# A change to a kernel

A Trainium2 kernel in raw Bass. Each change is traced through the code before it is run; then its result is given, and at the end why.

## The inputs

From the reference program:

~~~python
D_MODEL = 1024
BATCH = 1
SEQ = 256
DEPTH = 1
N_META = 16
HEAD_DIM = 64
MIX_WIDTH = D_MODEL
W_A = MIX_WIDTH // 2
W_B = MIX_WIDTH - W_A
N_HEADS_A = W_A // HEAD_DIM
N_HEADS_B = W_B // HEAD_DIM
CONV_A_WIDTH = 3
CONV_B_WIDTH = 31
IN_PROJ_WIDTH = 3 * W_A + 2 * W_B
D_FF = ((8 * D_MODEL // 3 + 255) // 256) * 256
RMS_EPS = 1e-6
LN_EPS = 1e-5
DEPTH_2 = 2
BLOCK = 128
EPS = 1e-6
SB_HEADS = 8
SW_HEADS = 8
SW_KV_HEADS = 2
SW_GROUP = SW_HEADS // SW_KV_HEADS
WINDOW = 128
SB_WIDTH = SB_HEADS * HEAD_DIM
SW_Q_WIDTH = SW_HEADS * HEAD_DIM
SW_KV_WIDTH = SW_KV_HEADS * HEAD_DIM
EVEN_SPLITS = [SB_WIDTH, SB_WIDTH, SB_WIDTH, SW_Q_WIDTH, SW_KV_WIDTH, SW_KV_WIDTH]
EVEN_IN_WIDTH = sum(EVEN_SPLITS)
EVEN_OUT_WIDTH = SB_WIDTH + SW_Q_WIDTH
REL_BUCKETS = 32
REL_MAX_DIST = 128
MLA_HEADS = 16
MLA_NOPE_DIM = 64
MLA_ROPE_DIM = 32
MLA_V_DIM = 64
MLA_Q_RANK = 384
MLA_KV_RANK = 256
MLA_DOWN_WIDTH = MLA_Q_RANK + MLA_KV_RANK + MLA_ROPE_DIM
ROPE_THETA = 10000.0
def setup_inputs(seed=0):
    out = dict(first_inputs(seed))
    for name, value in second_inputs(seed + 1).items():
        if name != "x":
            out[name + "_2"] = value
    return out
def setup_inputs(seed=0):
    import zlib
    import numpy as np
    out = dict(_drawn_inputs(seed))
    spreads = {}
    factors = {'conv_b_bias': 2.803,
     'ln_b_bias': 5.278,
     'attn_norm_2': 6.967,
     'ffn_norm_2': 4.388,
     'even_sinks_2': 8.0,
     'mla_q_norm_2': 8.0,
     'mla_kv_norm_2': 8.0,
     'final_norm_2': 2.839}
    for name, (base, spread) in spreads.items():
        noise = np.random.default_rng([zlib.crc32(name.encode()), seed]).standard_normal(out[name].shape)
        drawn = base * np.exp(spread * noise) if base else spread * noise
        out[name] = __import__('jax').numpy.asarray(drawn.astype(out[name].dtype))
    for name, factor in factors.items():
        out[name] = (out[name] * factor).astype(out[name].dtype)
    return out
~~~

## The kernel

This version passes the check below. Parts that the changes do not touch are left out, as marked.

~~~python
from contextlib import ExitStack
import concourse.bass as bass
import concourse.mybir as mybir
import numpy as np
from concourse.alu_op_type import AluOpType as ALU
F32, F32R, I32 = mybir.dt.float32, mybir.dt.float32r, mybir.dt.int32
ACT = mybir.ActivationFunctionType
P = 128
D = 1024
KT = D // P
T = 256
NB = T // P
META = 16
TM = T + META
WA = 512
CT = WA // P
# ... lines 17 to 20 left out
HD = 64
NH = 8
MH = 16
QR, KVR, RD = 384, 256, 32
# ... lines 25 to 29 left out
TAPS_PE = 15
SLOT_COLS = QR // P * UQ
R = 4
# ... lines 33 to 68 left out
def constants():
# ... lines 70 to 77 left out
    half = RD // 2
    freqs = np.power(np.float32(10000.0), -np.arange(half, dtype=np.float32) / np.float32(half))
    c[:, C_FR] = freqs[i % half]
    c[:, C_SG] = np.where(i % RD < half, -1.0, 1.0)
# ... lines 82 to 91 left out
def build(nc, a, out):
    ctx = ExitStack()
    with ctx:
# ... lines 95 to 101 left out
        x0f = sb("x0", [P, 2 * KT * TM], F32R)
        x1f = sb("x1", [P, 2 * KT * T], F32R)
        xi = x0f[:, :].rearrange("p (k a t) -> p k a t", a=2, t=TM)
        x0, x1 = (w_[:, 0:2 * KT * T].rearrange("p (k a t) -> p k a t", a=2, t=T) for w_ in (x0f, x1f))
# ... lines 106 to 117 left out
        oner = sb("oner", [P, P], F32R)
# ... lines 119 to 133 left out
        bank = [ctx.enter_context(nc.psum_tensor(f"bank{i}", [P, 512], F32)) for i in range(8)]
# ... lines 135 to 154 left out
        MQ, MK, MQR, MKR = 0, 8 * T, 16 * T, 20 * T
        va_ = [un[:, TM * j:TM * (j + 1)] for j in range(8)]
        b1 = [un[:, 8 * TM + T * j:8 * TM + T * (j + 1)] for j in range(2)]
        g1, u1, sl, pr = ([un[:, 3072 + T * (2 * q + j):3072 + T * (2 * q + j + 1)] for j in range(2)]
                          for q in range(4))
# ... lines 160 to 166 stand in the diff
        ub = un[:, U0:U0 + CT * TM].rearrange("p (c t) -> p c t", t=TM)
        Z0 = U0 + CT * TM
        zb = un[:, Z0:Z0 + CT * T].rearrange("p (c t) -> p c t", t=T)
        g_hi, g_lo = (x1f[:, c_:c_ + 2 * GP].rearrange("p (a n) -> p a n", a=2) for c_ in (2 * CT * T, 2 * CT * T + 2 * GP))
        zsq = un[:, 0:CT * T].rearrange("p (c t) -> p c t", t=T)
# ... lines 172 to 178 left out
        at = [un[:, 3072 + A3 * j:3072 + A3 * (j + 1)] for j in range(8)]
        ident = con[:, C_ID:C_ID + P]
        ones = oner[:, :].bitcast(F32)
# ... lines 182 to 186 left out
        hi_done, lo_done, prod = sem("hi_done"), sem("lo_done"), sem("products_done")
# ... lines 188 to 190 left out
        S = {}
        def g(name):
            if name not in S:
                S[name] = sem(name)
            return S[name]
# ... lines 196 to 209 left out
        def ein_source(j):
# ... lines 211 to 213 left out
            if j < 12:
                half, c0 = (j - 8) % 2, 2 * WA + (j - 8) // 2 * 2 * P
                return tiles_of(w, 4 * half, 4 * half + 4, c0, 2 * P)
# ... lines 217 to 219 left out
        def _(sp):
# ... lines 221 to 247 left out
            def swiglu_stage(f):
                base = SLOT0[f"gu{f}"]
                with sp.Fori(0, FT // 2) as i:
                    for j in range(4):
                        w = (gate, up)[j % 2][f]
                        load(base + 4 * i + j, tiles_of(w, 0, KT, (2 * i + j // 2) * P, P), (base + j) % R)
                base = SLOT0[f"down{f}"]
# ... lines 255 to 279 left out
        def ev(stage, j):
            return EV0[stage] + j + 1
# ... lines 282 to 291 left out
        for n_, c_ in SUMS:
# ... lines 293 to 328 left out
        def stick_banks(i):
            return ((bank[4], bank[5]), (bank[6], bank[0]), (bank[2], bank[3]))[i % 3]
# ... lines 331 to 342 left out
        def value_views(dst, vi, b, slot, par, window):
            half = slice(HD * par, HD * (par + 1))
# ... lines 345 to 368 left out
        def _(pe):
# ... lines 370 to 386 left out
            def spin(n, o):
                for _ in range(n):
                    pe.matmul(o, oner[:, :], spin_x, start=False, stop=False, skip_group_check=True)
# ... lines 390 to 393 left out
            def kt_outer(stage, x, ready, n=T, c0=0, bank_free=None, nt=2, after=None):
# ... lines 395 to 398 left out
                for k in range(KT):
# ... lines 400 to 402 left out
                    for j in range(nt):
# ... lines 404 to 408 left out
                        if k == KT - 1:
                            ins.then_inc(prod, 1)
                if after:
                    after(KT - 1)
            def square_sum(name):
                def add(k):
# ... lines 415 to 420 left out
            def tile8(s, r, t, x, n=T, c0=0, wide=False):
# ... lines 422 to 428 left out
                ins.then_inc(prod, 1)
# ... lines 430 to 439 left out
            def stat_rows(n):
                pe.wait_ge(g("rstd_done"), n + 3)
                for b in range(NB):
                    ins = pe.matmul(bank[7][:, b * P:(b + 1) * P], rstd[:, b:b + 1].broadcast_to([P, P]), ident,
                                    start=b == 0, stop=b == NB - 1, skip_group_check=True)
                ins.then_inc(g("stat_rows_done"), 1)
# ... lines 446 to 494 left out
            for q, (t0, t1) in enumerate(((0, META), (META, META + P), (META + P, TM))):
                w_ = t1 - t0
                ins = pe.matmul(bank[7][:, t0:t1], rstd[0:w_, q:q + 1].broadcast_to([w_, P]), ident[0:w_, 0:w_],
                                start=q == 0, stop=q == 2, skip_group_check=True)
# ... lines 499 to 511 left out
            def out_part(s):
# ... lines 513 to 522 left out
                ins.then_inc(prod, 1)
            def ln_sums(p_):
                for b in range(NB):
                    for i in range(CT):
                        src = zb if p_ == 0 else zsq
                        ins = pe.matmul(bank[7][:, b:b + 1], src[:, i, b * P:(b + 1) * P], onec[:, 0:1],
                                        start=i == 0 and b == 0, stop=i == CT - 1, skip_group_check=True)
                ins.then_inc(g("ln_sum"), 1)
            def ln_rows(factors):
                for b in range(NB):
                    ins = pe.matmul(bank[7][:, b * P:(b + 1) * P], factors[b].broadcast_to([P, P]), ident, start=b == 0,
                                    stop=b == NB - 1, skip_group_check=True)
# ... lines 535 to 552 left out
            def square_stage(ph, x, ready, bank_free):
                stage = PHASE[ph]
                kt_outer(stage, x, ready, bank_free=bank_free)
                sm, c0 = evac_sem(ph)
                s0, t0 = SLOT0[stage], TILE0[stage]
                for j in range(2, 4):
                    pe.wait_ge(bank_free[0], bank_free[1] - 3 + j)
                    tile8(s0 + j, (s0 + j) % R, t0 + j, x, wide=True)
# ... lines 561 to 569 stand in the diff
            def gate_up(f, x, ready, bank_free, n):
                if f == 0:
                    kt_outer("gu0", x, ready, bank_free=bank_free, nt=3, after=square_sum("x0"))
                else:
# ... lines 574 to 581 stand in the diff
                ph = {0: 1, 1: 3, 2: 5}[f]
                s0, t0 = SLOT0[f"down{f}"], TILE0[f"down{f}"]
                sm, c0 = evac_sem(ph)
                def body(i, first):
                    for m in range(4):
                        if first:
# ... lines 588 to 590 left out
                        for c in range(3):
                            pe.wait_ge(lo_done, s0 + 12 * i + 3 * m + c + 1)
                            for k in range(DK[c]):
# ... lines 594 to 596 left out
                                w_ = wt((s0 + 3 * m + c) % R, k * P)
                                if f"down{f}" in WIDE:
                                    ins = mm2(acc(t0 + m, 2 * T), w_, hid[:, kk], kk == 0, kk == FT - 1)
                                else:
                                    ins = mm3(acc(t0 + m), w_, (hid[:, kk, 0], hid[:, kk, 1]), kk == 0, kk == FT - 1)
                            ins.then_inc(prod, 1)
# ... lines 603 to 609 left out
            spin(12, bank[5][:, 0:T])
            stat_sum(0)
            spin(13, bank[5][:, 0:T])
            stat_rows(0)
            spin(16, bank[5][:, 0:T])
            gate_up(0, x0, x_ready(0), (g("sq_done"), SQ0["y0"] + 8), 1)
            down_stage(0)
            spin(9, bank[5][:, 0:T])
            stat_sum(2)
            spin(13, bank[5][:, 0:T])
            stat_rows(2)
            spin(16, bank[5][:, 0:T])
            X = x0
            kt_outer("ein", X, x_ready(1), bank_free=(g("sq_done"), SQ0["y1"] + 8), nt=3, after=square_sum("x1"))
            s0, t0 = SLOT0["ein"], TILE0["ein"]
            for j in range(3, 8):
# ... lines 626 to 630 left out
                if j == 3:
                    stat_rows(3)
            def values(j, stage_slot, t, x, kts, cols, first, last):
# ... lines 634 to 640 left out
                ins.then_inc(prod, 1)
            HALVES = ((0, HD), (HD, 2 * HD))
            def sb_scores(i):
# ... lines 644 to 649 left out
                zs = stick_banks(i)
                q = [[w_[p0:p1, QA + T * i:QA + T * (i + 1)] for w_ in (arh, arl)] for p0, p1 in HALVES]
                for b in (1, 0):
                    kk = [[w_[p0:p1, KA_ + T * i + P * b:KA_ + T * i + P * (b + 1)] for w_ in (arh, arl)]
                          for p0, p1 in HALVES]
                    mm3_pair([z[:, T * (1 - b):T * (2 - b)] for z in zs], kk, q, b == 1, b == 0)
                for z in zs:
                    pe.matmul(z[:, P:T + P], identr[:, :], maskr[:, :].unsqueeze(1).broadcast_to([P, NB, P]),
                              start=False, stop=True, skip_group_check=True).then_inc(g("sb_scores_done"), 1)
            def sb_sums(h):
                pe.wait_ge(g("sp_lo"), h + 1)
                c = stick_banks(h // 2)[h % 2]
                parts = [w_[:, h % 2, :] for w_ in (sph, spl)]
                for x in parts:
                    pe.matmul(c[:, T:A4], trir[:, :], x[:, T:A4], start=False, stop=False, skip_group_check=True)
                for x in parts:
                    pe.matmul(c[:, P:T], trir[:, :], x[:, P:T], start=False, stop=False, skip_group_check=True)
                for x in parts:
                    ins = pe.matmul(c[:, T + P:A4], oner[:, :], x[:, P:T], start=False, stop=True, skip_group_check=True)
                ins.then_inc(g("sb_sums_done"), 1)
# ... lines 670 to 687 left out
            def weighted(n, h, pt, vsl, ready, count, done):
                pe.wait_ge(ready, count)
                o = bank[(7, 1)[(n // 2) % 2]]
                if h % 2 == 0 and n >= 4:
                    pe.wait_ge(g("o_lo"), n // 2 - 1)
                v0, v1 = ([w_[:, b, vsl, :] for w_ in (vh, vl)] for b in range(NB))
                mm3(o[:, 0:T], v0, [x[:, T:A4] for x in pt], h % 2 == 0, False)
                mm3(o[:, P:T], v1, [x[:, P:T] for x in pt], False, h % 2 == 1).then_inc(done, 1)
            pe.wait_ge(g("mats_done"), 4)
            def turn(n, base):
                pe.wait_ge(g("p_done"), 2 * (base + n + 1))
                if n >= 2:
                    pe.wait_ge(g("pt_lo"), base + n - 1)
                elif base == 0:
                    pe.wait_ge(g("w_done"), NH - 1 + n)
                tb = turn_bank(base, n)
                for c in range(3):
                    ins = pe.transpose(tb[:, (c + 1) % 3 * P:((c + 1) % 3 + 1) * P], at[4 + n % 2][:, c * P:(c + 1) * P], ident)
                ins.then_inc(g("turned"), 1)
            def sm_scores(i, base, parts):
                if i >= 2:
                    pe.wait_ge(g("t_done"), 2 * (base + 2 * (i - 1)))
                elif base == 0:
                    pe.wait_ge(g("w_done"), NH - 4 + 2 * i)
# ... lines 712 to 714 left out
                zs = score_banks(base, i)
# ... lines 716 to 722 left out
            def two(c0, p0=0, p1=P):
                return [w_[p0:p1, c0:c0 + T] for w_ in (arh, arl)]
# ... lines 725 to 727 left out
            for t in range(2 * NH + 2):
# ... lines 729 to 736 left out
                if 0 <= t - 3 < NH:
                    h = t - 3
                    if h == 0:
                        pe.wait_ge(g("v_lo"), 4)
                    weighted(h, h, [w_[:, h % 2, :] for w_ in (wph, wpl)], h, g("w_lo"), h + 1, g("sb_pv_done"))
# ... lines 742 to 747 stand in the diff
                    if h == 0:
                        pe.wait_ge(g("v_lo"), 8)
                    vs = NH + 2 * (h // 4) + h % 2
                    weighted(NH + h, h, [w_[:, h % 2, :] for w_ in (wph, wpl)], vs, g("pt_lo"), h + 1, g("sm_pv_done"))
            square_stage(2, x1, lambda k: pe.wait_ge(g("o_lo"), k + 1), (g("pt_lo"), NH))
# ... lines 753 to 759 left out
            stat_rows(SUM_I["x3"])
# ... lines 761 to 768 left out
            ins.then_inc(prod, 1)
            stat_sum(SUM_I["q"])
            s0, t0 = SLOT0["uq"], TILE0["uq"]
            spin(10, bank[5][:, 0:T])
            pe.wait_ge(g("cl_done"), 5)
            pe.wait_ge(g("kr_in"), 1)
            for s in range(4):
                pe.wait_ge(lo_done, s0 + s + 1)
                for u in range(3):
                    n = 3 * s + u
                    if n == 3:
                        stat_rows(SUM_I["q"])
                    elif n == 4:
                        stat_sum(SUM_I["kv"])
                    elif n == 6:
                        stat_rows(SUM_I["kv"])
# ... lines 785 to 788 left out
                    ins.then_inc(prod, 1)
            s0, t0 = SLOT0["ukv"], TILE0["ukv"]
            for s in range(4):
                pe.wait_ge(lo_done, s0 + s + 1)
                for u in range(4):
# ... lines 794 to 808 left out
                    ins.then_inc(prod, 1)
# ... lines 810 to 813 left out
            spin(12, bank[5][:, 0:T])
# ... lines 815 to 817 left out
            for t in range(-2, MH + 2):
                if t == 0:
                    pe.wait_ge(g("v_lo"), 16)
# ... lines 821 to 825 left out
                if t >= 2:
                    h = t - 2
                    weighted(2 * NH + h, h, [w_[:, h % 2, :] for w_ in (wph1, wpl1)], h, g("pt_lo"), NH + h + 1, g("sm_pv_done"))
# ... lines 829 to 832 left out
            for n in range(4):
                b, half = n // 2, n % 2
                for q in range(4):
                    k = 4 * half + q
# ... lines 837 to 842 left out
        def _(po):
# ... lines 844 to 854 left out
            for i in range(CT):
                po.wait_ge(g("ch_in"), 2 * i + 2)
                po.tensor_tensor(ub[:, i, :], va_[i % 2], va_[2 + i % 2], ALU.mult).then_inc(g("U_done"), 1)
                po.wait_ge(g("U_done"), i + 1)
                for k in range(KA):
# ... lines 860 to 868 left out
                    else:
# ... lines 870 to 872 left out
                        po.tensor_tensor(cav[i], cav[i], cterm, ALU.add).then_inc(g("cav_done"), 1)
# ... lines 874 to 888 left out
            for kv in range(2):
                for half in range(2):
                    po.dma_start(kbd[HD * half:HD * (half + 1), kv, :], kbf[HD * kv:HD * (kv + 1), :]).then_inc(g("kbd_landed"), 16)
# ... lines 892 to 898 left out
        def _(act):
# ... lines 900 to 903 left out
            def hi(s):
# ... lines 905 to 907 left out
                if s >= R:
                    act.wait_ge(prod, slot_end(s - R))
# ... lines 910 to 926 left out
            def operand(ph, m, name):
                act.wait_ge(g("res_done"), 8 * ph + m + 1)
                if ph == 5:
                    act.activation(ybuf[:, m, :], res[:, m, :], ACT.Copy, scale=col("final_norm_2", m)).then_inc(g("xg_done"), 1)
                else:
                    gn, g0 = PGAIN[ph]
                    act.activation(OPER[ph][0][:, m, 0:T], res[:, m, :], ACT.Copy, scale=col(gn, g0 + m)).then_inc(g("xh_done"), 1)
                square(name, m, res[:, m, :])
            def phase_product(ph, m):
                b = acc_bank(ph, m)
                if ph < 2:
                    act.wait_ge(prod, ph_tile_event(ph, m))
# ... lines 939 to 943 left out
                    act.activation(ybuf[:, m, :], b, ACT.Copy, scale=col(post, m)).then_inc(g("y_done"), 1)
# ... lines 945 to 969 left out
            def swiglu_steps(f, n):
                s0, e0 = SLOT0[f"gu{f}"], EV0[f"gu{f}"]
                def loop_hi(i, q):
                    s = s0 + q
                    if isinstance(i, int):
                        return hi(s + 4 * i)
                    act.wait_ge(ld[s % R], 16 * i + 16 * (s // R + 1))
                    act.wait_ge(prod, 4 * i + (e0 + q - R + 1))
                    act.copy(whi[:, s % R, 0:D], raw[:, s % R, 0:D]).then_inc(hi_done, 1)
# ... lines 979 to 988 left out
                    act.copy(dst, pr[kk]).then_inc(g("hh_done"), 1)
                def half(i, j):
                    act.wait_ge(prod, 4 * i + (e0 + j + 1))
                    act.copy(tmp[j], halves(TILE0[f"gu{f}"] + j)[1]).then_inc(g("half_copied"), 1)
                def body(i):
# ... lines 994 to 1003 stand in the diff
                    hidden(i, 0)
                    half(i, 3)
                    silu(i, 1)
                    hidden(i, 1)
                body(0)
# ... lines 1009 to 1011 left out
            def x_hi(k):
                act.wait_ge(g("x_turned"), k + 1)
                act.activation(xi[:, k, 0], bank[k][:, 0:TM], ACT.Copy, scale=col("pre_mix_norm", k)).then_inc(g("xt_hi"), 1)
# ... lines 1015 to 1042 left out
            for j in range(20):
# ... lines 1044 to 1063 left out
                if j in DIAG_STEP:
# ... lines 1065 to 1070 left out
                    for q in range(n3 * part, n3 * (part + 1)):
                        d, c_ = (TAPS_PE * (i % 2) + q) * P, q * CT + i
                        act.activation(arh[:, d:d + P], ident, ACT.Copy, scale=cwr[:, c_:c_ + 1].bitcast(F32)).then_inc(g("diag_hi"), 1)
# ... lines 1074 to 1093 left out
            def values(vi, b, ps, slot, event):
                act.wait_ge(prod, event)
                if vi >= 2:
                    act.wait_ge(g("v_lo"), vt_count(vi - 2))
                window = vi in (4, 5)
                n = 2 * HD if window else 4 * HD
                act.activation(vt[vi % 2][:, 0:n], ps[:, 0:n], ACT.Copy, scale=rstd[:, b:b + 1]).then_inc(g("v_in"), 1)
# ... lines 1101 to 1110 left out
            def softplus_tail(t):
                l_ = at[4 + t % 2]
                act.wait_ge(g("l_step"), 3 * t + 1)
                act.activation(l_, l_, ACT.Exp, scale=-1.0).then_inc(g("l_step"), 1)
            def softplus_end(t):
                l_ = at[4 + t % 2]
                act.wait_ge(g("l_step"), 3 * t + 2)
                act.activation(l_, l_, ACT.Ln, bias=1.0).then_inc(g("l_step"), 1)
            def magnitude(t):
                act.wait_ge(g("sb_scores_done"), t + 1)
# ... lines 1121 to 1126 stand in the diff
                if j == 1:
                    factor(SUM_I["x1"], rB[:, 0:T])
                    qk_hi(0)
                    qk_hi(1)
                elif 2 <= j < 8:
                    qk_hi(j)
                elif j in (9, 11):
                    for b in range(NB):
                        vi = j - 9 + b
                        values(vi, b, bank[(t0 + 8 + vi) % 4], 4 * (vi // 2), ev("ein", j))
                elif 12 <= j < 16:
                    qk_hi(j - 4)
                elif j == 17:
                    act.preload_act_table_set("natural_log_exp_and_others")
# ... lines 1141 to 1146 stand in the diff
                act.wait_ge(*pair_ready(pair))
# ... lines 1148 to 1168 stand in the diff
                if t == 2:
                    act.wait_ge(g("kbd_landed"), 64)
                    act.copy(arh[:, KBD:KBD + 2 * T], un[:, 2560:2560 + 2 * T]).then_inc(g("kb_hi"), 1)
            def softmax_step(t, base, heads, part):
                if 2 <= t <= heads + 1:
                    n = t - 2
                    act.wait_ge(g("turned"), base + n + 1)
                    if n >= 2:
                        act.wait_ge(g("sm_pv_done"), base + n - 1)
                    elif base == 0:
                        act.wait_ge(g("sb_pv_done"), NH - 1 + n)
                    else:
                        act.wait_ge(prod, ev("ukv", 15))
                    act.copy(part[:, n % 2, P:A4], turn_bank(base, n)[:, 0:A3]).then_inc(g("pt_hi"), 1)
                if t < heads:
                    act.wait_ge(g("t_done"), 2 * (base + t + 1))
                    if t >= 2:
                        act.wait_ge(g("turned"), base + t - 1)
                    elif base == 0:
                        act.wait_ge(g("sp_lo"), NH - 1 + t)
                    for b, c0, c1 in ((0, 0, P), (1, P, A3)):
                        act.activation(at[4 + t % 2][:, c0:c1], at[t % 2][:, c0:c1], ACT.Exp, scale=-1.0,
                                       bias=st[:, t % 2, b:b + 1],
                                       accum_out=st[:, t % 2, 4 + b:5 + b]).then_inc(g("exp_done"), 1)
                    if base == 0:
                        act.activation(st[:, t % 2, 6:8], st[:, t % 2, 0:2], ACT.Exp,
                                       bias=sinkb[:, t:t + 1]).then_inc(g("exp_done"), 1)
                if t >= 4 and t % 2 == 0:
                    o_hi((base + NH + t - 4) // 2)
# ... lines 1198 to 1207 left out
            for j in range(6):
# ... lines 1209 to 1211 left out
                for c in {1: (0, 1), 2: (2,), 3: (3,), 4: (4,)}.get(j, ()):
                    gn, g0, nm, m = latent(c)
                    act.wait_ge(g("c_in"), c + 1)
                    act.activation(x1h[:, c, :], cbuf[:, c, :], ACT.Copy, scale=col(gn, g0)).then_inc(g("ch_done"), 1)
                    square(nm, m, cbuf[:, c, :])
            factor(SUM_I["q"], rBq)
            def rot_hi(r):
                act.wait_ge(g("rot_done"), r + 1)
                if r == 0:
                    for par in range(2):
                        o = MKR + T * par
                        ins = act.activation(arh[:, o:o + T], rot_buf(0)[0], ACT.Copy, scale=con[:, C_PAR + par:C_PAR + par + 1])
# ... lines 1224 to 1238 left out
            for s in range(4):
# ... lines 1240 to 1244 left out
                for b in range(NB):
                    values(6 + 2 * s + b, b, bank[(t0 + 4 * s + 2 + b) % 4], 4 * s, ev("ukv", 4 * s + 2 + b))
# ... lines 1247 to 1253 left out
            for n in range(4):
                b, half = n // 2, n % 2
                act.wait_ge(g("out_turned"), n + 1)
                act.activation(ybuf_tok(b)[:, 512 * half:512 * (half + 1)], bank[n][:, :], ACT.Copy,
                               scale=rstd[:, b:b + 1]).then_inc(g("final_done"), 1)
        @block.vector
        def _(v):
# ... lines 1261 to 1272 left out
            def add_square(name, m):
# ... lines 1274 to 1277 left out
                if m == 1:
                    if n > 0:
                        v.wait_ge(g("stat_sum_done"), n)
                    v.tensor_tensor(ssq[:, :], sq[:, 0, :], sq[:, 1, :], ALU.add).then_inc(g("ssq_done"), 1)
                else:
                    v.wait_ge(g("ssq_done"), SS0[name] + m - 1)
                    v.tensor_tensor(ssq[:, :], ssq[:, :], sq[:, m % 2, :], ALU.add).then_inc(g("ssq_done"), 1)
            def variance(n):
                v.wait_ge(g("stat_sum_done"), n + 1)
                v.tensor_scalar(var[:, 0:NB], bank[6 if SUMS[n][0] in PE_SUMMED else 7][:, 0:NB], 1.0 / WIDTH[SUMS[n][0]], RMS_EPS, ALU.mult, ALU.add).then_inc(g("var_done"), 1)
            def operand_lo(ph, m):
                gn, g0 = PGAIN[ph]
                v.wait_ge(g("xh_done"), 8 * min(ph, 4) + m + 1)
                v.scalar_tensor_tensor(OPER[ph][1][:, m, 0:T], res[:, m, :], col(gn, g0 + m),
                                       OPER[ph][0][:, m, 0:T].bitcast(F32), ALU.mult, ALU.subtract).then_inc(g("xl_done"), 1)
# ... lines 1293 to 1296 left out
            def phase_product(ph, m):
# ... lines 1298 to 1300 left out
                v.wait_ge(prod, ph_tile_event(ph, m))
                a_, b_ = halves(TILE0[PHASE[ph]] + m)
                v.tensor_tensor(res[:, m, :], res[:, m, :], a_, ALU.add).then_inc(own, 1)
# ... lines 1304 to 1307 left out
                v.tensor_tensor(res[:, m, :], res[:, m, :], b_, ALU.add).then_inc(g("res_done"), 1)
# ... lines 1309 to 1317 left out
            def post_norm(ph):
# ... lines 1319 to 1322 left out
                def scaled(q):
                    ins = v.tensor_tensor(tmp2[q % 2], ybuf[:, 2 * q:2 * q + 2, :], row, ALU.mult)
                    if q < 3:
                        ins.then_inc(g("yt_done"), 1)
                    else:
                        ins.then_inc(g("rB_done"), 1)
                def added(m):
                    q = m // 2
                    if m % 2 == 0 and q < 3:
                        v.wait_ge(g("yt_done"), 3 * ph + q + 1)
                    elif m % 2 == 0:
                        v.wait_ge(g("rB_done"), n + 2)
                    v.tensor_tensor(res[:, m, :], res[:, m, :], tmp2[q % 2][:, m % 2, :], ALU.add).then_inc(g("res_done"), 1)
                scaled(0)
                for q in range(4):
                    added(2 * q)
                    added(2 * q + 1)
                    join(ph, 2 * q)
                    if q < 3:
                        scaled(q + 1)
                    join(ph, 2 * q + 1)
            def rope_table(which):
                if which == 0:
# ... lines 1346 to 1348 left out
                    v.tensor_scalar(ang, posf, con[:, C_FR:C_FR + 1], None, ALU.mult).then_inc(own, 1)
                    v.wait_ge(own, tick())
                else:
                    v.wait_ge(g("sin_done"), 1)
                    v.tensor_scalar(sinb[:, :], sinb[:, :], con[:, C_SG:C_SG + 1], None, ALU.mult).then_inc(own, 1)
                    tick()
                magic = 1.5 * 2.0 ** 23
                v.tensor_scalar(turns, ang, float(1.0 / (2.0 * np.pi)), 0.25 * which, ALU.mult, ALU.add).then_inc(own, 1)
                v.wait_ge(own, tick())
                v.tensor_scalar(turns, turns, magic, None, ALU.add).then_inc(own, 1)
                v.wait_ge(own, tick())
                v.tensor_scalar(turns, turns, magic, None, ALU.subtract).then_inc(own, 1)
                v.wait_ge(own, tick())
                src = ang
                for c in TWO_PI:
                    v.scalar_tensor_tensor(posf, turns, -c, src, ALU.mult, ALU.add).then_inc(own, 1)
                    v.wait_ge(own, tick())
                    src = posf
                v.tensor_scalar(posf, posf, float(np.pi / 2.0) * which, LIM, ALU.add, ALU.min).then_inc(own, 1)
# ... lines 1368 to 1377 left out
            def swiglu_steps(f, n):
                s0, e0, t0 = SLOT0[f"gu{f}"], EV0[f"gu{f}"], TILE0[f"gu{f}"]
                def loop_lo(i, q):
                    s = s0 + q
                    if isinstance(i, int):
                        return lo(s + 4 * i)
                    v.wait_ge(hi_done, 4 * i + (s + 1))
                    v.tensor_tensor(wlo[:, s % R, 0:D], raw[:, s % R, 0:D], whi[:, s % R, 0:D].bitcast(F32),
                                    ALU.subtract).then_inc(lo_done, 1)
                def added(i, j):
                    kk = j // 2
                    J = 2 * i + (FT * f + kk)
                    if not (isinstance(J, int) and J < 2):
                        v.wait_ge(g("silu_done") if j % 2 == 0 else g("sw_done"), J - 1)
                    v.wait_ge(g("half_copied"), 4 * i + (2 * FT * f + j + 1))
                    v.tensor_tensor((g1, u1)[j % 2][kk], bank[(t0 + j) % 4][:, 0:T], tmp[j], ALU.add).then_inc(g("halves_added"), 1)
                def scaled(i, j):
                    kk = j // 2
                    v.wait_ge(g("halves_added"), 4 * i + (2 * FT * f + j + 1))
                    v.tensor_tensor((g1, u1)[j % 2][kk], (g1, u1)[j % 2][kk], rB[:, 0:T],
                                    ALU.mult).then_inc(g("g1_done") if j % 2 == 0 else g("u1_done"), 1)
                def product(i, kk):
# ... lines 1400 to 1404 left out
                    v.tensor_tensor(pr[kk], u1[kk], sl[kk], ALU.mult).then_inc(g("sw_done"), 1)
                def hidden_lo(i, kk):
# ... lines 1407 to 1411 left out
                        dst, h_ = (arf[:, bass.ds(i * (4 * T) + (2 * kk + a_) * T, T)] for a_ in (1, 0))
                    v.tensor_tensor(dst, pr[kk], h_.bitcast(F32), ALU.subtract).then_inc(g("hl_done"), 1)
                def body(i):
                    loop_lo(i, 3)
                    if isinstance(i, int) and i == 0:
# ... lines 1417 to 1429 stand in the diff
                    loop_lo(i, 6)
                    scaled(i, 2)
                    hidden_lo(i, 0)
                    added(i, 3)
                    scaled(i, 3)
# ... lines 1435 to 1440 left out
            v.memset(oner[:, :].bitcast(F32), 1.0).then_inc(g("mats_done"), 1)
# ... lines 1442 to 1449 left out
            def x_lo(k):
                v.wait_ge(g("xt_hi"), k + 1)
                v.scalar_tensor_tensor(xi[:, k, 1], bank[k][:, 0:TM], col("pre_mix_norm", k),
                                       xi[:, k, 0].bitcast(F32), ALU.mult, ALU.subtract).then_inc(g("xt_lo"), 1)
# ... lines 1454 to 1470 left out
            v.tensor_scalar(var[0:META, 0:1], st[0:META, 0, 0:1], 1.0 / D, RMS_EPS, ALU.mult, ALU.add).then_inc(own, 1)
            tick()
            v.tensor_scalar(var[:, 1:3], st[:, 0, 1:3], 1.0 / D, RMS_EPS, ALU.mult, ALU.add).then_inc(g("var_done"), 1)
# ... lines 1474 to 1482 left out
            v.tensor_tensor(wtab, bank[4][0:NH, 0:JJ], negm_w, ALU.add).then_inc(g("tab_copied"), 1)
            v.wait_ge(g("cwr_done"), 1)
            v.tensor_tensor(cwl, cwb[:, (KB - TAPS_PE) * CT:KB * CT], cwr[:, :].bitcast(F32), ALU.subtract).then_inc(g("cw_split"), 1)
            def evacuate(j):
                if j < 2:
                    v.wait_ge(g("rB_done"), 1)
                v.wait_ge(prod, ev("in", j))
# ... lines 1490 to 1506 left out
                v.tensor_tensor(dst, src[:, 0:n], factors, ALU.mult).then_inc(done, 1)
            def glu(i):
                v.wait_ge(g("sg_done"), i + 1)
                v.tensor_tensor(gb[:, i, PAD:GP], va_[i % 2], va_[4 + i % 2], ALU.mult).then_inc(g("G_done"), 1)
            def glu_low(i):
                v.wait_ge(g("glu_hi"), i + 1)
                v.tensor_tensor(g_lo[:, i % 2, :], gb[:, i, :], g_hi[:, i % 2, :].bitcast(F32), ALU.subtract).then_inc(g("glu_lo"), 1)
            cwl3 = cwl.rearrange("p (q i) -> p q i", i=CT)
            def diagonals_lo(i):
# ... lines 1516 to 1518 left out
                v.tensor_tensor(arl[:, d:d + TAPS_PE * P].rearrange("p (q n) -> p q n", n=P),
                                ident.unsqueeze(1).broadcast_to([P, TAPS_PE, P]),
                                cwl3[:, :, i:i + 1].broadcast_to([P, TAPS_PE, P]), ALU.mult).then_inc(g("diag_lo"), 1)
            KV_ = KB - TAPS_PE
            last = [0, 0]
            def tap(i, k):
                w_ = cwb[:, k * CT + i:k * CT + i + 1]
                x = gb[:, i, k:k + T]
                dst = zb[:, i, :] if k % 2 == 0 else sq[:, i % 2, :]
                if k == 0:
# ... lines 1529 to 1531 left out
                    v.tensor_scalar(dst, x, w_, col("conv_b_bias", i), ALU.mult, ALU.add).then_inc(own, 1)
                elif k == 1:
                    v.tensor_scalar(dst, x, w_, None, ALU.mult).then_inc(own, 1)
                elif k < KV_:
                    v.wait_ge(own, last[k % 2])
                    v.scalar_tensor_tensor(dst, x, w_, dst, ALU.mult, ALU.add).then_inc(own, 1)
                else:
                    v.wait_ge(own, max(last))
                    v.tensor_tensor(zb[:, i, :], zb[:, i, :], sq[:, i % 2, :], ALU.add).then_inc(own, 1)
                last[k % 2] = tick()
            def join_taps(i):
                v.wait_ge(g("taps_done"), i + 1)
                v.wait_ge(own, owned[0])
                v.tensor_tensor(zb[:, i, :], zb[:, i, :], bank[4 + i][:, 0:T], ALU.add).then_inc(g("z_done"), 1)
            def mix_lo(i):
                v.wait_ge(g("mixh_done"), i + 1)
                v.tensor_tensor(x1l[:, i, :], b1[i % 2], x1h[:, i, :].bitcast(F32), ALU.subtract).then_inc(g("mixl_done"), 1)
            work = [(i, k) for i in range(CT) for k in range(KV_ + 1)]
            joined = 0
            for j in range(20):
# ... lines 1552 to 1554 left out
                if j >= 16:
# ... lines 1556 to 1558 left out
                    v.tensor_tensor(b1[i % 2], b1[i % 2], cav[i], ALU.mult).then_inc(g("ya_done"), 1)
# ... lines 1560 to 1582 left out
            v.tensor_scalar(mean, bank[7][:, 0:NB], 1.0 / WA, None, ALU.mult).then_inc(g("mean_done"), 1)
            v.wait_ge(g("ln_bcast"), 1)
            for i in range(CT):
                v.tensor_tensor(zb[:, i, :], zb[:, i, :], bank[7][:, 0:T], ALU.subtract).then_inc(g("zc_done"), 1)
# ... lines 1587 to 1589 left out
            v.tensor_scalar(var[:, 0:NB], bank[7][:, 0:NB], 1.0 / WA, LN_EPS, ALU.mult, ALU.add).then_inc(g("var_done"), 1)
            v.wait_ge(g("ln_bcast"), 2)
            for i in range(CT):
                v.scalar_tensor_tensor(zb[:, i, :], zb[:, i, :], col("ln_b_gain", i), bank[7][:, 0:T],
                                       ALU.mult, ALU.mult).then_inc(g("lnt_done"), 1)
            for i in range(CT):
                v.wait_ge(g("yb_hi"), i + 1)
                v.tensor_tensor(x1l[:, CT + i, :], sy[:, i, :], x1h[:, CT + i, :].bitcast(F32), ALU.subtract).then_inc(g("mixl_done"), 1)
# ... lines 1598 to 1604 left out
            def qk_in(n, t):
                v.wait_ge(prod, ev("ein", n if n < 8 else n + 4))
# ... lines 1607 to 1609 left out
                scale = HD ** -0.5 if n < 4 or 8 <= n < 12 else 1.0
                v.scalar_tensor_tensor(dst, bank[t % 4][:, 0:T], scale, rB[:, 0:T], ALU.mult, ALU.mult).then_inc(g("qk_in"), 1)
            def qk_lo(n):
                v.wait_ge(g("qk_hi"), n + 1)
                o = qk_offset(n)
                v.tensor_tensor(arl[:, o:o + T], tmp[n % 4], arh[:, o:o + T].bitcast(F32), ALU.subtract).then_inc(g("qk_lo"), 1)
            def v_lo(vi, b, slot):
                v.wait_ge(g("v_hi"), 2 * (vi + 1))
                window = vi in (4, 5)
                for par in range(2):
                    dst, src = value_views(vl, vi, b, slot, par, window)
                    h_, _s = value_views(vh, vi, b, slot, par, window)
# ... lines 1622 to 1627 stand in the diff
                evac_first = 2 <= j < 8 or 12 <= j < 17
                if not evac_first:
                    lo(s0 + j + 3)
                if j == 0:
                    variance(n)
# ... lines 1633 to 1643 left out
                elif j in (9, 11):
                    if j == 9:
                        v.wait_ge(g("v_zero"), 2)
                    for b in range(NB):
                        v_lo(j - 9 + b, b, 4 * ((j - 9) // 2))
                elif 12 <= j < 17:
                    qk_in(j - 4, t0 + j)
                    lo(s0 + j + 3)
# ... lines 1652 to 1657 stand in the diff
                v.wait_ge(g("o_hi"), pair + 1)
# ... lines 1659 to 1670 stand in the diff
                    if h >= 2:
                        v.wait_ge(g("sb_pv_done"), h - 1)
# ... lines 1673 to 1682 stand in the diff
                                    arh[:, KBD:KBD + 2 * T].bitcast(F32), ALU.subtract).then_inc(g("kb_lo"), 1)
            def softmax_step(t, base, heads, part, part_lo):
                if t < heads:
                    v.wait_ge(g("scores_done"), base + t + 1)
                    if base == 0 and t < 2:
                        v.wait_ge(g("w_lo"), NH - 3 + t)
                    s_ = st[:, t % 2, :]
                    for b, c0, c1 in ((0, 0, P), (1, P, A3)):
                        if base == 0:
# ... lines 1692 to 1694 left out
                        z = score_banks(base, t // 2)[t % 2][:, T * b:T * b + c1 - c0]
                        v.tensor_tensor_reduce(at[t % 2][:, c0:c1], z, bias, -1.0, first,
                                               ALU.add, ALU.min, s_[:, b:b + 1]).then_inc(g("t_done"), 1)
                if 1 <= t <= heads:
                    n = t - 1
                    s_ = st[:, n % 2, :]
                    v.wait_ge(g("exp_done"), 3 * (n + 1) if base == 0 else 3 * NH + 2 * (n + 1))
                    total = s_[:, 4:6]
                    if base == 0:
                        total = s_[:, 8:10]
                        v.tensor_tensor(total, s_[:, 4:6], s_[:, 6:8], ALU.add).then_inc(own, 1)
# ... lines 1706 to 1708 left out
                    for b, c0, c1 in ((0, 0, P), (1, P, A3)):
                        x = at[4 + n % 2][:, c0:c1]
                        v.tensor_scalar(x, x, s_[:, 10 + b:11 + b], None, ALU.mult).then_inc(g("p_done"), 1)
                if 2 <= t <= heads + 1:
                    n = t - 2
                    v.wait_ge(g("pt_hi"), base + n + 1)
                    v.tensor_tensor(part_lo[:, n % 2, P:A4], turn_bank(base, n)[:, 0:A3],
                                    part[:, n % 2, P:A4].bitcast(F32), ALU.subtract).then_inc(g("pt_lo"), 1)
                if t >= 4 and t % 2 == 0:
                    o_lo((base + NH + t - 4) // 2)
# ... lines 1719 to 1730 left out
            def c_in(c):
                v.wait_ge(prod, ev("mdown", c))
                v.tensor_tensor(cbuf[:, c, :], acc_tile("mdown", c), rB[:, 0:T], ALU.mult).then_inc(g("c_in"), 1)
            def c_lo(c):
                gn, g0, nm, m = latent(c)
                v.wait_ge(g("ch_done"), c + 1)
                v.scalar_tensor_tensor(x1l[:, c, :], cbuf[:, c, :], col(gn, g0), x1h[:, c, :].bitcast(F32),
                                       ALU.mult, ALU.subtract).then_inc(g("cl_done"), 1)
                add_square(nm, m)
            def rotate(r):
# ... lines 1741 to 1743 left out
                v.tensor_tensor(x, x, cosb[:, :], ALU.mult).then_inc(own, 1)
                tick()
                v.tensor_tensor(y, y, sinb[:, :], ALU.mult).then_inc(own, 1)
                v.wait_ge(own, tick())
                v.tensor_tensor(x, x, y, ALU.add).then_inc(g("rot_done"), 1)
            def rot_lo(r):
                v.wait_ge(g("rp_hi"), r + 1)
                if r == 0:
                    for par in range(2):
                        o = MKR + T * par
                        ins = v.scalar_tensor_tensor(arl[:, o:o + T], rot_buf(0)[0], con[:, C_PAR + par:C_PAR + par + 1],
                                                     arh[:, o:o + T].bitcast(F32), ALU.mult, ALU.subtract)
                else:
                    o = MQR + T * (r - 1)
                    ins = v.tensor_tensor(arl[:, o:o + T], rot_buf(r)[0], arh[:, o:o + T].bitcast(F32), ALU.subtract)
# ... lines 1759 to 1761 left out
            for j in range(6):
# ... lines 1763 to 1775 left out
                elif j == 5:
                    c_lo(4)
                    v.wait_ge(prod, ev("mdown", 5))
                    v.tensor_tensor(rot_buf(0)[0], acc_tile("mdown", 5), rB[:, 0:T], ALU.mult).then_inc(g("kr_in"), 1)
# ... lines 1780 to 1784 left out
            scale = (HD + RD) ** -0.5
            def q_in(s, u):
                n = 3 * s + u
                v.wait_ge(prod, ev("uq", n))
# ... lines 1789 to 1796 left out
                v.scalar_tensor_tensor(dst, acc_tile("uq", n), scale, rBq, ALU.mult, ALU.mult).then_inc(g("uq_in"), 1)
            def split_lo(hi_sem, lo_sem, n, o):
                v.wait_ge(hi_sem, n + 1)
                v.tensor_tensor(arl[:, o:o + T], tmp[n % 4], arh[:, o:o + T].bitcast(F32), ALU.subtract).then_inc(lo_sem, 1)
# ... lines 1801 to 1820 left out
            for s in range(4):
                for u in range(2):
                    n = 2 * s + u
                    v.wait_ge(prod, ev("ukv", 4 * s + u))
# ... lines 1825 to 1828 left out
                    v.tensor_tensor(tmp[n % 4], acc_tile("ukv", 4 * s + u), rB[:, 0:T], ALU.mult).then_inc(g("kn_in"), 1)
# ... lines 1830 to 1835 left out
            v.wait_ge(g("v_lo"), 16)
# ... lines 1837 to 1858 left out
~~~

## The check

Each version is built for the chip and then run in the instruction-level simulator with its race detector on. The run must end, and the outputs must be finite and agree with the reference within bounds. A version can fail by a data race, a semaphore race, a deadlock, NaN or inf, wrong values, a read of memory that it has not written, or a refusal by the build. The simulator fills memory that was never written with NaN and refuses most reads of bytes that still belong to an earlier tile.

## Change 1, to the kernel above

~~~diff
--- before.py
+++ after.py
@@ -160,7 +160,7 @@
         A3, A4 = 3 * P, 4 * P
         sph, spl, wph, wpl, wph1, wpl1 = (
             w_[:, c_:c_ + 2 * A4].rearrange("p (a n) -> p a n", a=2)
-            for w_, c_ in ((x0f, 0), (x0f, 2 * A4), (x0f, 4 * A4), (x0f, 6 * A4), (x1f, 0), (x1f, 2 * A4)))
+            for w_, c_ in ((x1f, 4 * A4), (x1f, 6 * A4), (x0f, 4 * A4), (x0f, 6 * A4), (x1f, 0), (x1f, 2 * A4)))
         GP = PAD + TM
         gb = un[:, 3072:3072 + CT * GP].rearrange("p (c t) -> p c t", t=GP)
         U0 = 3072 + CT * GP
@@ -561,9 +561,9 @@
                 for j in range(4, 8):
                     pe.wait_ge(sm, c0 + j - 3)
                     tile8(s0 + j, (s0 + j) % R, t0 + j, x, wide=True)
-            def gu_body(f, i, x, j0=0):
+            def gu_body(f, i, x, j0=0, j1=4):
                 s0, t0 = SLOT0[f"gu{f}"], TILE0[f"gu{f}"]
-                for j in range(j0, 4):
+                for j in range(j0, j1):
                     if not (isinstance(i, int) and i == 0):
                         pe.wait_ge(g("halves_added"), 4 * i + (2 * FT * f + j - 3))
                     tile8(s0 + 4 * i + j, (s0 + j) % R, t0 + j, x, wide=f"gu{f}" in WIDE)
@@ -574,8 +574,13 @@
                     kt_outer(f"gu{f}", x, ready, bank_free=bank_free)
                     stat_sum(n)
                 pe.wait_ge(bank_free[0], bank_free[1])
-                gu_body(f, 0, x, 3 if f == 0 else 2)
-                stat_rows(n)
+                if f == 0:
+                    gu_body(f, 0, x, 3)
+                    stat_rows(n)
+                else:
+                    gu_body(f, 0, x, 2, 3)
+                    stat_rows(n)
+                    gu_body(f, 0, x, 3)
                 with pe.Fori(1, FT // 2) as i:
                     gu_body(f, i, x)
             def down_stage(f):
@@ -742,6 +747,7 @@
                 if 1 <= t <= NH:
                     sb_sums(t - 1)
                 if 1 <= u <= NH:
+                    spin(4, bank[7][:, T:2 * T])
                     turn(u - 1, 0)
                 if u >= 2:
                     h = u - 2
@@ -994,10 +1000,10 @@
                     loop_hi(i, 3)
                     half(i, 0)
                     loop_hi(i, 4)
+                    half(i, 1)
+                    loop_hi(i, 5)
                     if isinstance(i, int) and i == 0:
                         factor(n, rB[:, 0:T])
-                    half(i, 1)
-                    loop_hi(i, 5)
                     silu(i, 0)
                     half(i, 2)
                     loop_hi(i, 6)
@@ -1121,6 +1127,11 @@
                 if t >= 2:
                     act.wait_ge(g("sp_lo"), t - 1)
                 act.activation(at[4 + t % 2], stick_banks(t // 2)[t % 2][:, P:A4], ACT.Abs).then_inc(g("l_step"), 1)
+            def softplus_high(h):
+                act.wait_ge(g("sp_done"), h + 1)
+                if h >= 2:
+                    act.wait_ge(g("sb_sums_done"), h - 1)
+                act.activation(sph[:, h % 2, P:A4], at[4 + h % 2], ACT.Copy, scale=-1.0).then_inc(g("sph_done"), 1)
             s0, t0 = SLOT0["ein"], TILE0["ein"]
             for j in range(18):
                 hi(s0 + j + 3)
@@ -1141,6 +1152,10 @@
                     magnitude(0)
                     softplus_tail(0)
                     softplus_end(0)
+                    magnitude(1)
+                    softplus_high(0)
+                    softplus_tail(1)
+                    softplus_end(1)
                     for b in range(NB):
                         values(4 + b, b, bank[(t0 + 17 + b) % 4], NH, ev("ein", 17))
             def o_hi(pair):
@@ -1148,21 +1163,20 @@
                 act.copy(pair_dst(pair)[0], bank[(7, 1)[pair % 2]][:, 0:T]).then_inc(g("o_hi"), 1)
             def stick_step(t):
                 h = t - 2
-                if 1 <= t < NH:
+                if 2 <= t < NH:
                     magnitude(t)
-                if 1 <= t <= NH:
-                    act.wait_ge(g("sp_done"), t)
-                    if t >= 3:
-                        act.wait_ge(g("sb_sums_done"), t - 2)
-                    act.activation(sph[:, (t - 1) % 2, P:A4], at[4 + (t - 1) % 2], ACT.Copy, scale=-1.0).then_inc(g("sph_done"), 1)
-                if 1 <= t < NH:
+                if 2 <= t <= NH:
+                    softplus_high(t - 1)
+                if 2 <= t < NH:
                     softplus_tail(t)
                 if 0 <= h < NH:
                     act.wait_ge(g("sb_sums_done"), h + 1)
+                    if h == 0:
+                        act.wait_ge(g("v_lo"), 8)
                     if h >= 4:
                         act.wait_ge(g("w_lo"), h - 3)
                     act.activation(at[h % 4], stick_banks(h // 2)[h % 2][:, P:A4], ACT.Exp).then_inc(g("w_done"), 1)
-                if 1 <= t < NH:
+                if 2 <= t < NH:
                     softplus_end(t)
                 if t >= 4 and t % 2:
                     o_hi((t - 4) // 2)
@@ -1417,13 +1431,16 @@
                         variance(n)
                         added(i, 0)
                         loop_lo(i, 4)
+                        added(i, 1)
+                        loop_lo(i, 5)
                         v.wait_ge(g("rB_done"), n + 2)
+                        scaled(i, 0)
                     else:
                         added(i, 0)
                         loop_lo(i, 4)
-                    scaled(i, 0)
-                    added(i, 1)
-                    loop_lo(i, 5)
+                        scaled(i, 0)
+                        added(i, 1)
+                        loop_lo(i, 5)
                     scaled(i, 1)
                     product(i, 0)
                     added(i, 2)
@@ -1622,6 +1639,12 @@
                     ins = v.tensor_tensor(dst, src, h_.bitcast(F32), ALU.subtract)
                     if window or par == 1:
                         ins.then_inc(g("v_lo"), 1)
+            def softplus(h):
+                v.wait_ge(g("l_step"), 3 * h + 3)
+                v.scalar_tensor_tensor(at[4 + h % 2], stick_banks(h // 2)[h % 2][:, P:A4], 0.0, at[4 + h % 2], ALU.max, ALU.add).then_inc(g("sp_done"), 1)
+            def softplus_lo(h):
+                v.wait_ge(g("sph_done"), h + 1)
+                v.scalar_tensor_tensor(spl[:, h % 2, P:A4], at[4 + h % 2], -1.0, sph[:, h % 2, P:A4].bitcast(F32), ALU.mult, ALU.subtract).then_inc(g("sp_lo"), 1)
             s0, t0 = SLOT0["ein"], TILE0["ein"]
             n = SUM_I["x1"]
             for j in range(18):
@@ -1652,6 +1675,9 @@
                     if j > 12:
                         qk_lo(j - 5)
                 elif j == 17:
+                    softplus(0)
+                    softplus_lo(0)
+                    softplus(1)
                     for b in range(NB):
                         v_lo(4 + b, b, NH)
             def o_lo(pair):
@@ -1659,12 +1685,9 @@
                 h_, l_ = pair_dst(pair)
                 v.tensor_tensor(l_, bank[(7, 1)[pair % 2]][:, 0:T], h_.bitcast(F32), ALU.subtract).then_inc(g("o_lo"), 1)
             v.tensor_scalar(sinkn[:, :], sinkb[:, :], -1.0, None, ALU.mult).then_inc(g("sink_turned"), 1)
-            v.wait_ge(prod, ev("ein", 17))
             def stick_step(t):
-                if 1 <= t <= NH:
-                    h = t - 1
-                    v.wait_ge(g("l_step"), 3 * h + 3)
-                    v.scalar_tensor_tensor(at[4 + h % 2], stick_banks(h // 2)[h % 2][:, P:A4], 0.0, at[4 + h % 2], ALU.max, ALU.add).then_inc(g("sp_done"), 1)
+                if 3 <= t <= NH:
+                    softplus(t - 1)
                 if 3 <= t <= NH + 2:
                     h = t - 3
                     v.wait_ge(g("w_done"), h + 1)
@@ -1673,10 +1696,8 @@
                     v.tensor_copy(wph[:, h % 2, P:A4], at[h % 4]).then_inc(g("wph_done"), 1)
                     v.wait_ge(g("wph_done"), h + 1)
                     v.tensor_tensor(wpl[:, h % 2, P:A4], at[h % 4], wph[:, h % 2, P:A4].bitcast(F32), ALU.subtract).then_inc(g("w_lo"), 1)
-                if 1 <= t <= NH:
-                    h = t - 1
-                    v.wait_ge(g("sph_done"), h + 1)
-                    v.scalar_tensor_tensor(spl[:, h % 2, P:A4], at[4 + h % 2], -1.0, sph[:, h % 2, P:A4].bitcast(F32), ALU.mult, ALU.subtract).then_inc(g("sp_lo"), 1)
+                if 2 <= t <= NH:
+                    softplus_lo(t - 1)
                 if t == 2:
                     v.wait_ge(g("kb_hi"), 1)
                     v.tensor_tensor(arl[:, KBD:KBD + 2 * T], un[:, 2560:2560 + 2 * T],
~~~

### Trace

1. The diff by hunk.
- Views: `sph`, `spl` move from `x0f` columns 0..2047 to `x1f` at `4*A4` and `6*A4`, columns 2048..4095.
- PE `gu_body` gains `j1`; for f>0 `stat_rows(n)` moves between tile 2 and tile 3. Bank 7, `prod`, `rstd_done`.
- PE attention loop: `spin(4, bank[7][:, T:2*T])` before `turn(u-1, 0)`.
- ACT swiglu `body(0)`: `factor` moves after `half(0,1)`, `loop_hi(0,5)`.
- ACT: new `softplus_high`; head 1's steps and `softplus_high(0)` move to j==17; `stick_step` guards start at 2; new wait `v_lo >= 8` at h==0.
- DVE swiglu i==0: `added(0,1)`, `loop_lo(0,5)` move before the `rB_done` wait.
- DVE: `softplus(0)`, `softplus_lo(0)`, `softplus(1)` move to j==17; `v.wait_ge(prod, ev("ein", 17))` removed.

2. New place of `sph`/`spl`. A4 = 512, each view is 1024 columns, `x1f` has 2*8*256 = 4096, so 3072+1024 = 4096 fits. `wph1`, `wpl1` hold 0..2047, no overlap. Does the range collide with `x1` as the attention output? `square_stage(2, x1, ... o_lo >= k+1)` shows pair k lands in `x1` k-tile k. If it follows the `(k a t)` view, k-tile k is columns 512k..512k+511, so 2048..4095 are pairs 4..7; the `x1h`/`x1l` and `pair_dst` definitions are left out. Under that view, pair 4 is written by `o_hi((0+8+4-4)//2)` after `pair_ready(4)`, a PE event of `weighted(NH+1)`. PE runs `sb_sums(7)` at t=8, and matmuls complete in program order per the Trainium skill, "TensorE: Matmul & The Clock Gate". The window `weighted` calls come at u>=2; `u` is left out, but `turn` waits `w_done >= NH-1+n`, which follows `sb_sums_done`, so they come late. `softplus_lo(7)` precedes `sb_sums(7)` through `sp_lo >= 8`. The layout of pairs 0..3 stays open.

3. First reads of the new bytes. `sb_sums` reads `x[:, T:A4]`, `x[:, P:T]`; `softplus_lo` reads `P:A4`. All lie in `P:A4`, written by `softplus_high` and `softplus_lo` before `sph_done` and `sp_lo`. Earlier users of `x1f` (mixer, `g_hi`, earlier operands) finish stages before "ein". The removed `prod >= ev("ein",17)` wait guarded `x0f` against PE's reads of `x0`; the remaining `x0f` writer `wph` waits `w_done >= 1`, which now follows `v_lo >= 8`, which follows `values(4+b)` and its wait on `ev("ein",17)`. That closes it.

4. Semaphore counts, ACT. `l_step`: head 0 gives 1,2,3; `magnitude(1)` 4; `softplus_tail(1)` waits 4, gives 5; `softplus_end(1)` waits 5, gives 6. `softplus_high(0)` waits `sp_done >= 1`; DVE `softplus(0)` waits `l_step >= 3`, met. `softplus_lo(0)` waits `sph_done >= 1`; `softplus(1)` waits 6. In `stick_step(2)`: `magnitude(2)` waits `sp_lo >= 1`, `softplus_high(1)` waits `sp_done >= 2`. DVE t=2 does `softplus_lo(1)`, t=3 `softplus(2)`, t=8 `softplus(7)` and `softplus_lo(7)`. All eight of each occur once, in order.

5. Cycle through j==17? ACT now needs `sb_scores_done >= 2` before `values(4+b)`; both increments come from `sb_scores(0)`, whose first one `magnitude(0)` already awaited at this point. DVE `softplus(0)` precedes `v_lo(4+b)`, and needs only ACT steps ahead of `values`. The lines for `lo(s0+j+3)` at j==17 come before it (`evac_first` is false). `v_lo >= 8` on ACT at t=2: DVE's `v_lo(4,5)` need `v_hi`, from `values`, which ACT issued earlier. Count: vi 0..3 give 4, vi 4,5 give 2 each, total 8. DVE's `qk_lo` of j==16 comes before `softplus(0)`. No cycle in the printed lines.

6. PSUM at j==17. `magnitude(1)` reads bank 5, `softplus(0)` reads bank 4, possibly together: different banks. `softplus(1)` reads bank 5 after `l_step >= 6`, behind ACT's read. `sb_sums(0)` writes bank 4 after `sp_lo >= 1`. `values` read banks 0..3. `sb_scores(1)` uses banks 6 and 0; its waits are left out, and it formerly could lean on nothing moved here except timing. `at[4]`, `at[5]` are `un` 4608..5375; `at[0]` starts at 3072 and is first written after `v_lo >= 8`, which covers `vt` should it lie there. Whether `vt` reaches `at[4..5]` is left out; `magnitude(0)` wrote `at[4]` before `values` already, `at[5]` is new there.

7. The new spin. It writes bank 7, columns 256..511, with `start=False`, no waits, at u=1..8. `weighted` uses `bank[(7,1)[(n//2)%2]]` columns 0..255: pairs 0, 2, 4, 6 are in bank 7. The spin clears no bits and touches other columns, so values hold. Is it ordered against readers? ACT `o_hi` and DVE `o_lo` read `bank[7][:, 0:T]` for even pairs. The Trainium skill, "PSUM — Partial Sum Buffer", states that two engines on one bank and quadrant collide even on disjoint columns.

8. Running the loop. With u = t-8 or thereabouts (loop of 18 trips; u reaches 9 for h=7 at t=17, so u = t-8 fits). Pair 4: `weighted(8)` at u=2, `weighted(9)` at u=3, then `sm_pv_done` rises. The next PE instruction, u=4, after the left-out `sm_scores` lines, is the spin into bank 7, ahead of the waits of `turn(3)`. ACT's `o_hi(4)` runs in `softmax_step(4)`, released by that event; DVE `o_lo(4)` follows. What has PE seen by then? `weighted(10)` at u=4 comes after the spin and waits `o_lo >= 4`, pairs 0..3 only; `o_lo >= 5` is awaited at `weighted(12)`, u=6. So spins at u=4, 5, 6 precede any `o_lo` wait covering pair 4. Indirectly: `turn(3)` waits `p_done >= 8`, from DVE step 4 ahead of `o_lo(4)` in that step. `turn(4)` at u=5 waits `p_done >= 10`, DVE step 5, after `o_lo(4)`, but the spin of u=5 comes before it. `sm_scores(i)` waits `t_done >= 4(i-1)`; its placement is left out, and `t_done` of DVE step 5 (12) belongs to no printed wait before u=4 (i=3 waits 8). ACT can reach `o_hi(4)` only after `turned >= 3` and exp of head 4; nothing places it after the u=4 or u=5 spins by a semaphore, since spins increment nothing and `o_hi(4)` needs only events from u=3. The spins at u=4 and u=5 are unordered against the reads of bank 7. Pair 6 repeats this at u=8. Byte ranges differ, bank and quadrants are the same.

9. Unwritten memory under the spin. `bank[7][:, 256:512]` was written earlier only up to TM = 272 in the printed lines; a `start=True` matmul of `stat_rows` or `weighted` clears bank 7's bits, so the first spin matmul after it overwrites and later ones add to written data. Nobody reads it.

10. Swiglu reorder. ACT `loop_hi(0,5)` needs `prod` for tile 1; PE issues tiles 0,1 in `kt_outer` before `stat_rows`. For f>0, `stat_rows` waits `rstd_done`, downstream of `variance(n)`, first in DVE's body. Tile 3 needs `lo_done` of slot 3, issued before `variance`. DVE `added(0,1)` waits `half_copied`, given before `factor`; `scaled(0,0)` follows `rB_done >= n+2`. `added` uses no `rB`. No cycle, and counts are unchanged.

11. Weighing. The swiglu, softplus and view changes close on printed waits, with `pair_dst` and `vt` layouts unseen. The spin in bank 7 is a PE write without order against `o_hi(4)`/`o_lo(4)` reads of the same bank, on disjoint columns; the earlier spins all use bank 5 at times without readers shown. A detector that judges by bank should report it; one judging by bytes would let it pass. The forecast is a PSUM bank conflict.

Verdict before the run: it fails with a data race (chance of passing: 40 in 100).

### Result

The version failed with a data race.

~~~text
PsumBankConflict: PSUM bank conflict (core 0): PE WRITE(bank7) and the earlier DVE READ(bank7) both use PSUM bank 7, partitions 0-31, and nothing orders them: the earlier instruction is DVE instruction #564 and engine PE is only synchronized with DVE instructions through #563.
Prior Instruction I-8727 : DVE TensorTensor wait:S[o_hi]>=3 out=[dt.float32r@x1_set+1280:[[4096, 128], [1, 256]]] in=[dt.float32@bank7_set:[[512, 128], [1, 256]], dt.float32@x1_set+1024:[[4096, 128], [1, 256]]] op=AluOpType.subtract  update:S[o_lo]++1
Current Instruction I-3364 :  PE Matmult out=[dt.float32@bank7_set+256:[[512, 128], [1, 256]]] in=[dt.float32r@oner_set:[[128, 128], [0, 2], [1, 128]], dt.float32r@oner_set:[[128, 128], [1, 128]]] start_tensor_calc=False stop_tensor_calc=False tile_size=(128, 128) tile_position=(0, 0) 
~~~

## Trying a fix

Steps 7 and 8 found the fault: the spin is I-3364, at column 256 of bank 7. I-8727, `o_lo(2)`, waits `o_hi` >= 3; DVE #564 falls outside PE's #563. Pair 2 shows it before pair 4. The spin needs a bank already handed over, as `turn` obtains.

~~~diff
--- before.py
+++ after.py
@@ -701,5 +701,4 @@
             pe.wait_ge(g("mats_done"), 4)
             def turn(n, base):
-                pe.wait_ge(g("p_done"), 2 * (base + n + 1))
                 if n >= 2:
                     pe.wait_ge(g("pt_lo"), base + n - 1)
@@ -707,4 +706,7 @@
                     pe.wait_ge(g("w_done"), NH - 1 + n)
                 tb = turn_bank(base, n)
+                if base == 0:
+                    spin(4, tb[:, 0:T])
+                pe.wait_ge(g("p_done"), 2 * (base + n + 1))
                 for c in range(3):
                     ins = pe.transpose(tb[:, (c + 1) % 3 * P:((c + 1) % 3 + 1) * P], at[4 + n % 2][:, c * P:(c + 1) * P], ident)
@@ -748,5 +750,4 @@
                     sb_sums(t - 1)
                 if 1 <= u <= NH:
-                    spin(4, bank[7][:, T:2 * T])
                     turn(u - 1, 0)
                 if u >= 2:
~~~

From `turn(2)` on, `pt_lo` orders the spin behind the last reads if the turn banks alternate; for the first two turns `w_done` likely covers banks 4 and 5. The transposes overwrite the columns. The risk is that `turn_bank` is left out and `p_done` may have protected a first use, or that a later fault was hidden. Counts stay equal and no wait closes a new cycle, so a pass is likely. Chance of passing: 82 in 100.

The patched version passed the check.

The run confirms that no bank conflict is left and that no other fault stood behind this one; the patched version was not run on a chip. The patch cures the fault: the filler writes the bank that the transposes take next, after their bank waits. It gives up filler during the `pt_lo` and `w_done` waits. That the banks alternate, and that `w_done` covers banks 4 and 5, were guesses at the left-out `turn_bank`. The swiglu and softplus hunks were not tested alone.

## Why change 1 failed

The rule that decides the case is in the Trainium skill, "PSUM — Partial Sum Buffer": two engines on one bank and quadrant collide even on disjoint columns. A chip would be harmed when the two overlap: status 1004 and wrong read data.

Before the change, `weighted(8)` was the next printed write to bank 7 after pair 2, and its wait `o_lo >= n // 2 - 1` covers that pair's read. The spins of u=1 and u=2 stand ahead of it.

The trace in hindsight. Right instruction and bank, wrong reader. Step 7 decided it: the spin has no waits, and the bank rule covers disjoint columns. Step 8 followed pairs 4 and 6 and skipped pair 2, the one reported, although step 7 listed it. Those later conflicts were not run; the patched version has no spin in bank 7, so it lacks them.

Step 10 has a slip: `variance(n)` is not first in DVE's body, since `loop_lo(i, 3)` stands before it, as the step's next sentence itself assumes; its conclusion does not rest on this.

Step 8 guessed u = t-8; steps 2 and 6 rested on left-out layouts. The message bears out the view of step 2 for pair 2 and shows that the detector judges by bank. The pass finds no fault in the changes of steps 2 to 6 and 10, in the simulator only.

To carry over. When a filler matmul is added into spare columns of a PSUM bank, list every ScalarE and VectorE access, read or write, of that bank in the partition quadrants that the filler writes. Each must be ordered before the filler, through a PE wait, or after it, through a wait on an increment carried by the filler or by a later PE matmul, transpose or drain (not a trailing nop); disjoint columns give no protection.
